# A change to a kernel

A Trainium2 kernel in raw Bass. Each change is traced through the code before it is run; then its result is given, and at the end why.

## The inputs

From the reference program:

~~~python
D_MODEL = 1024
BATCH = 1
SEQ = 512
DEPTH = 1
CHUNK = 64
Q_BLOCK = 128
ROPE_THETA = 500000.0
NORM_EPS = 1e-6
A_HEADS = 8
A_HEAD_DIM = 64
IDX_HEADS = 8
IDX_DIM = 64
TOPK_KEYS = 256
B_HEADS = 4
B_QK_DIM = 64
B_V_DIM = 2 * B_QK_DIM
ROT_DIM = A_HEAD_DIM // 4
N_EXPERTS = 32
TOP_EXPERTS = 4
D_EXPERT = 1024
SWIGLU_LIMIT = 7.0
SWIGLU_ALPHA = 1.702
MOE_BLOCK = 128
SPLITS = (A_HEADS * A_HEAD_DIM,
          A_HEAD_DIM,
          A_HEAD_DIM,
          IDX_HEADS * IDX_DIM,
          IDX_DIM,
          IDX_HEADS,
          B_HEADS * 2 * B_QK_DIM,
          B_HEADS * 2 * B_QK_DIM,
          B_HEADS * B_V_DIM)
D_IN = sum(SPLITS)
SPLIT_OFFSETS = np.cumsum(SPLITS)[:-1].tolist()
D_MIX = A_HEADS * A_HEAD_DIM + B_HEADS * B_V_DIM
kernel_name = 'hybrid_dsa_diffattn_moe_block'
_drawn_inputs = setup_inputs
def setup_inputs(seed: int = 0) -> dict:
    key = jax.random.key(seed)
    ks = jax.random.split(key, 24)
    f32 = jnp.float32
    L = DEPTH
    nrm = lambda k, shape, scale: jax.random.normal(k, shape, f32) * scale
    gain = lambda k, shape: 1.0 + 0.02 * jax.random.normal(k, shape, f32)
    x = jax.random.normal(ks[0], (BATCH, SEQ, D_MODEL), f32)
    offsets = jax.random.randint(ks[1], (BATCH, 1), 0, 4096) * CHUNK
    positions = (offsets + jnp.arange(SEQ)[None, :]).astype(jnp.int32)
    return {
        'x': x,
        'positions': positions,
        'g_attn': gain(ks[2], (L, D_MODEL)),
        'w_in': nrm(ks[3], (L, D_MODEL, D_IN), D_MODEL ** -0.5),
        'g_qa': gain(ks[4], (L, A_HEAD_DIM)),
        'g_ka': gain(ks[5], (L, A_HEAD_DIM)),
        'g_idx_k': gain(ks[6], (L, IDX_DIM)),
        'lambda_q1': nrm(ks[7], (L, B_QK_DIM), 0.1),
        'lambda_k1': nrm(ks[8], (L, B_QK_DIM), 0.1),
        'lambda_q2': nrm(ks[9], (L, B_QK_DIM), 0.1),
        'lambda_k2': nrm(ks[10], (L, B_QK_DIM), 0.1),
        'g_qb': gain(ks[11], (L, B_QK_DIM)),
        'g_kb': gain(ks[12], (L, B_QK_DIM)),
        'g_subln': gain(ks[13], (L, B_V_DIM)),
        'w_o': nrm(ks[14], (L, D_MIX, D_MODEL), D_MIX ** -0.5),
        'g_ffn': gain(ks[15], (L, D_MODEL)),
        'w_router': nrm(ks[16], (L, D_MODEL, N_EXPERTS), D_MODEL ** -0.5),
        'b_router': nrm(ks[17], (L, N_EXPERTS), 0.01),
        'w_gu': nrm(ks[18], (L, N_EXPERTS, D_MODEL, 2 * D_EXPERT), D_MODEL ** -0.5),
        'b_gu': nrm(ks[19], (L, N_EXPERTS, 2 * D_EXPERT), 0.02),
        'w_down': nrm(ks[20], (L, N_EXPERTS, D_EXPERT, D_MODEL), D_EXPERT ** -0.5),
        'b_down': nrm(ks[21], (L, N_EXPERTS, D_MODEL), 0.02),
    }
def setup_inputs(seed=0):
    import zlib
    import numpy as np
    out = dict(_drawn_inputs(seed))
    spreads = {}
    factors = {'g_qa': 4.275,
     'g_ka': 6.712,
     'lambda_k2': 12.84,
     'b_gu': 5.723,
     'b_down': 6.583,
     'b_router': 3.193,
     'g_kb': 2.79}
    for name, (base, spread) in spreads.items():
        noise = np.random.default_rng([zlib.crc32(name.encode()), seed]).standard_normal(out[name].shape)
        drawn = base * np.exp(spread * noise) if base else spread * noise
        out[name] = __import__('jax').numpy.asarray(drawn.astype(out[name].dtype))
    for name, factor in factors.items():
        out[name] = (out[name] * factor).astype(out[name].dtype)
    return out
~~~

## The kernel

This version passes the check below. Parts that the changes do not touch are left out, as marked.

~~~python
import math
from contextlib import ExitStack
import numpy as np
import concourse.bass as bass
from concourse import mybir
ALU = mybir.AluOpType
ACT = mybir.ActivationFunctionType
AX = mybir.AxisListType
F32 = mybir.dt.float32
F32R = mybir.dt.float32r
BF16 = mybir.dt.bfloat16
I32 = mybir.dt.int32
U32 = mybir.dt.uint32
P = 128
SEQ, D = 512, 1024
T = SEQ // P
KD = D // P
CHUNK = 64
ROPE_THETA = 500000.0
EPS = 1e-6
HA, HI, HB, HD = 8, 8, 4, 64
ROT = HD // 4
HALF = ROT // 2
TOPK = min(256, SEQ // 4)
E, TOPE, DE = 32, 4, 1024
LIMIT, ALPHA = 7.0, 1.702
LAM_INIT = 0.8 - 0.6 * math.exp(0.0)
FAR = 2 ** 14
INV_FREQ = np.array([ROPE_THETA ** (-j / ROT) for j in range(0, ROT, 2)]).astype(np.float32)
ROUND_BY = 1.5 * 2.0 ** 23
TWO_PI = (201 / 32, 253 / 128 * 2.0 ** -10, 2 * math.pi - 201 / 32 - 253 / 128 * 2.0 ** -10)
PI_BELOW = 3.1415925
MASKED = -1e30
TAKEN = -3e38
O_AQ, O_AK, O_AV, O_IQ = 0, 512, 576, 640
O_IK, O_IW, O_BQ, O_BK, O_BV = 1152, 1216, 1224, 1736, 2248
CHUNKS = [("iq", [(O_IQ, 512)]), ("kvi", [(O_IK, 72), (O_AK, 128)]), ("aq", [(O_AQ, 512)]),
          ("bq", [(O_BQ, 512)]), ("bk", [(O_BK, 512)]), ("bv", [(O_BV, 512)])]
CH = {c[0]: i for i, c in enumerate(CHUNKS)}
C_IW, C_AV = 64, 136
WO = len(CHUNKS)
WIDTH = [sum(n for _, n in c[1]) for c in CHUNKS] + [512, 512]
ITEMS = [(c, t) for c in range(len(CHUNKS)) for t in range(T) if not (CHUNKS[c][0] == "iq" and t == 0)]
ITEM_NO = {it: u for u, it in enumerate(ITEMS)}
ROUNDS_TOPK = TOPK // 8
PARTS = 4
ATTEND_AT = {14: 2, 15: 2, 16: 2, 17: 2, 18: 3, 19: 3, 20: 3, 21: 3, 22: 4}
def has_heads(u):
    return CHUNKS[ITEMS[u][0]][0] != "bv"
def keys_of(t):
    return P * (t + 1)
def unit(n):
    if n < 16:
        return n // 8, 8 + n % 8
    if n < 32:
        return (n - 16) // 8, n % 8
    return n // 16, n % 16
UNITS = 16 * T
NO = {unit(n): n for n in range(UNITS)}
def product_of(n):
    if not 0 <= n < UNITS:
        return None
    t, j = unit(n)
    if j < 8:
        return ("B", t, j // 2) if j % 2 else None
    return ("A", t, j - 8)
LATE = {13: [("mix_a", 0)], 21: [("mix_a", 1)],
        30: [("mix_b", 0)], 32: [("mix_scale", 0), ("turn_y", 0, 0)], 33: [("turn_y", 0, 1)],
        36: [("mix_b", 1)], 38: [("mix_scale", 1)], 43: [("turn_y", 1, 0), ("turn_y", 1, 1)],
        44: [("mix_b", 2)], 46: [("mix_scale", 2)], 51: [("mix_a", 2)], 53: [("turn_y", 2, 1), ("turn_y", 2, 0)],
        59: [("mix_b", 3)], 61: [("mix_scale", 3)], 63: [("turn_y", 3, 1)], 66: [("mix_a", 3)], 67: [("turn_y", 3, 0)]}
for _t, _n in enumerate((34, 44, 54, 64)):
    for _k in range(KD):
        LATE.setdefault(_n + _k, []).append(("out_proj", _t, _k))
    for _d, _kind in ((8, "post"), (9, "turn_x1"), (9, "post_mean"), (10, "post_norm"), (11, "route")):
        LATE.setdefault(_n + _d, []).append((_kind, _t))
LATE[67].reverse()
def make_plan():
    pieces = list(range(4 * (WO + 2)))
    plan = []
    for k in range(0, KD, 2):
        m = pieces.pop(0)
        plan += [("turn_h", k), ("turn_h", k + 1), ("w_hi", m), ("w_lo", m)]
    plan += [("setup",)]
    scores = [("iscore", t, h) for t in range(1, T) for h in range(HI)]
    search = [("topk", t, r) for t in range(1, T) for r in range(ROUNDS_TOPK)]
    def next_search(n):
        for _ in range(n):
            if search and ("iscore", search[0][1], HI - 1) in plan:
                plan.append(search.pop(0))
    def lower():
        split = [st[1] for st in plan if st[0] == "w_lo"]
        ready = [st[1] for st in plan if st[0] == "w_hi" and st[1] not in split]
        if plan[-1][0] == "w_hi":
            ready = ready[:-1]
        plan.extend(("w_lo", m) for m in ready[:1])
    def attend(n):
        if n == UNITS + 5:
            plan.append(("biases",))
        if n < UNITS:
            t, j = unit(n)
            if t >= 1 and n in (8, 16 * t + 7):
                while search and search[0][1] <= t:
                    plan.append(search.pop(0))
                plan.append(("mask", t))
            plan.append(("score", n))
        if product_of(n - 1) and product_of(n - 1)[0] == "B":
            plan.append(("combine", product_of(n - 1)))
        if n >= 24:
            if pieces:
                plan.append(("w_hi", pieces.pop(0)))
            lower()
        if n >= 32:
            next_search(1)
        if product_of(n - 2):
            plan.append(("turn_p", product_of(n - 2)))
        if product_of(n - 3):
            plan.append(("values", product_of(n - 3)))
        plan.extend(LATE.get(n, []))
    attended = list(range(max(LATE) + 1))
    n_items = len(ITEMS)
    first_kv = ITEM_NO[(CH["kvi"], 0)]
    for s in range(n_items + 3):
        def back(d, keep=lambda name: name != "bv"):
            u = s - d
            return [u] if 0 <= u < n_items and keep(CHUNKS[ITEMS[u][0]][0]) else []
        def all_of(kind, us):
            for u in us:
                plan.append((kind, u))
        def not_bk(name):
            return name not in ("bk", "bv")
        def only_bk(name):
            return name == "bk"
        fill = ATTEND_AT.get(s, 0)
        all_of("square", back(1))
        for q in range(PARTS):
            if s < n_items:
                plan.append(("proj", s, q))
            if s >= first_kv + 5 and scores and ("turn_heads", first_kv + scores[0][1]) in plan:
                plan.append(scores.pop(0))
            if q < fill:
                attend(attended.pop(0))
            if q == 0:
                now = []
                while s < n_items and pieces and pieces[0] <= 4 * ITEMS[s][0] + 4 + ITEMS[s][1] \
                        and pieces[0] < 4 * WO:
                    now.append(pieces.pop(0))
                if s < n_items and pieces[0] // 4 == WO and ITEMS[s] == (CH["bv"], pieces[0] % 4 + 1):
                    now.append(pieces.pop(0))
                all_of("w_hi", now)
                all_of("sums", back(1))
            if q == 1:
                all_of("turn_heads", back(3, not_bk) + back(4, only_bk))
                all_of("heads_hi", back(2, not_bk))
                all_of("w_lo", now)
            if q == 2:
                all_of("heads_hi", back(3, only_bk))
                all_of("norm", back(1))
                all_of("heads_lo", back(2, not_bk))
            if q == 3:
                all_of("heads_lo", back(3, only_bk))
                all_of("rope", back(1))
            if s < n_items and q < (1 if s < 14 else 3 if s < 18 else 2 if s == 18 else 4):
                next_search(1)
    while attended:
        attend(attended.pop(0))
    return plan
PLAN = make_plan()
def number(kinds, count=lambda st: 1):
    at, out = 0, {}
    for st in PLAN:
        if st[0] in kinds:
            out[st] = at
            at += count(st)
    out["all"] = at
    return out
def turns_in(st):
    if st[0] == "turn_heads":
        name = CHUNKS[ITEMS[st[1]][0]][0]
        return {"iq": 2, "aq": 2, "bq": 2, "kvi": 1, "bk": 4}[name]
    return {"turn_h": 1, "turn_p": 1, "turn_y": 1, "turn_x1": 2, "route": 1}[st[0]]
TURN = number(("turn_h", "turn_heads", "turn_p", "turn_y", "turn_x1", "route"), turns_in)
SPLIT = number(("turn_h", "turn_y"), turns_in)
SCORE = number(("iscore", "score"))
PROD = number(("turn_p",))
COMBO = number(("combine",))
REL_PRODS = 2 * HA + HB
HEADED = [u for u in range(len(ITEMS)) if has_heads(u)]
NORMED = [u for u in HEADED if CHUNKS[ITEMS[u][0]][0] != "iq"]
N_TOPK_SCORES = HI * (T - 1)
NG, ND = KD, KD // 2
NCH = NG + ND
PER_ROUND = NCH * E
RAW, HL = 8, 4
LEAD = 2
SIG_TOP = 1.0 / (1.0 + math.exp(-ALPHA * LIMIT))
DENSE_AT = [(0, 3), (0, 5), (1, 1), (1, 3)]
ROUNDS = SEQ // P
def build(nc, x, positions, g_attn, w_in, g_qa, g_ka, g_idx_k, lambda_q1, lambda_k1,
          lambda_q2, lambda_k2, g_qb, g_kb, g_subln, w_o, g_ffn, w_router, b_router,
          w_gu, b_gu, w_down, b_down, out):
    with ExitStack() as ctx:
        at = {"free": 16512}
        def place(name, shape, dt, offset=None):
            size = int(np.prod(shape[1:])) * mybir.dt.size(dt)
            size = -(-size // 32) * 32
            if offset is None:
                offset = at["free"]
                at["free"] += size
            return nc.alloc_sbuf_tensor_at(name, shape, dt, offset=offset).ap()
        def sem(name):
            return ctx.enter_context(nc.semaphore(name))
        base = at["free"]
        W0 = place("W0", [P, 2, KD, 512], F32R)
        QA = place("QA", [P, HA, SEQ], F32R)
        W1 = place("W1", [P, 2, KD, 512], F32R)
        HT = place("HT", [P, 2, KD, SEQ], F32R)
        QB = place("QB", [P, 2 * HB, SEQ], F32R)
        KAI = place("KAI", [P, 2, 2, SEQ], F32R)
        stk = place("stk", [P, 2, 8, P], F32R)
        WR = place("WR", [P, 4, 1024], F32)
        VB = place("VB", [P, T, 512], F32)
        VA = place("VA", [P, T, HD], F32)
        raw = place("raw", [P, 4, 512], F32)
        sq = place("sq", [P, 2, 512], F32)
        work = [None] + [place(f"work{t}", [P, keys_of(t)], F32) for t in range(1, T)]
        rel = place("rel", [P, 2, SEQ], F32)
        maskA = [None] + [place(f"maskA{t}", [P, keys_of(t)], BF16) for t in range(1, T)]
        yA = place("yA", [P, 2, 512], F32)
        kept = at["free"]
        xs = place("xs", [P, T, D], F32, offset=base + 32768)
        squares = place("squares", [P, T, D], F32, offset=base + 49152)
        KB = W0
        IQ = QB
        Ew = raw
        PT = sq
        y = WR[:, 0, :]
        def yA_of(t):
            return yA[:, t, :] if t < 2 else y[:, 0:512]
        def yB_of(t):
            return y[:, 0:512] if t == 1 else y[:, 512:1024]
        def heads_yB(t):
            return yB_of(t).rearrange("p (h d) -> p h d", h=HB)
        def y_block(t, k):
            return yA_of(t)[:, k * P:(k + 1) * P] if k < 4 else yB_of(t)[:, (k - 4) * P:(k - 3) * P]
        xres = WR[:, 1, :]
# ... lines 247 to 250 left out
        GF = rel.rearrange("p a b -> p (a b)")
# ... lines 252 to 274 left out
        ident = place("ident", [P, P], F32)
        identb = place("identb", [P, P], BF16)
        causal = place("causal", [P, P], BF16)
        gcol = place("gcol", [P, KD], F32)
# ... lines 279 to 296 left out
        xroot = place("xroot", [P, T], F32)
        iw = place("iw", [P, T, HI], F32)
        top = place("top", [P, 8], F32)
        nmax = place("nmax", [P, 2, 16], F32)
# ... lines 301 to 315 left out
        tri = place("tri", [P, P], BF16)
        ones = place("ones", [P, P], BF16)
        tokf = place("tokf", [P, 1], F32)
        tokg = place("tokg", [P, T, E + 1, 5], BF16)
# ... lines 320 to 328 left out
        ps = ctx.enter_context(nc.psum_tensor("ps", [P, 8, 512], F32))
        S_BANK, TP_BANK, ACC, OB, OA = 0, 2, 4, 6, 7
        GU, DN, TP = 0, 4, 6
        hd = nc.dram_tensor("h_rows", (SEQ, D), F32).ap()
# ... lines 333 to 366 left out
        mask_ok = sem("mask_ok")
# ... lines 368 to 429 left out
        def rows_of(t):
            return slice(t * P, (t + 1) * P)
        def bc(row):
            return row[0].partition_broadcast(P)
# ... lines 434 to 442 left out
        SMALL = 16 * len(small)
        def name_of(u):
            return CHUNKS[ITEMS[u][0]][0]
        def wbuf(c):
            return {WO: HT, WO + 1: W1}.get(c, (W0, W1)[c % 2])
        def part_of(m):
            c, q = m // 4, m % 4
            return wbuf(c)[:, :, :, rows_of(q)] if c == WO else wbuf(c)[:, :, 2 * q:2 * q + 2, 0:WIDTH[c]]
        def split_w_lo(eng, m):
            b = part_of(m)
            eng.wait_ge(w_hi, m + 1)
            eng.tensor_tensor(b[:, 1], piece(m), b[:, 0].bitcast(F32), ALU.subtract).then_inc(w_lo, 1)
        def wait_wbuf(eng, m):
            c = m // 4
            if c == WO:
                eng.wait_ge(projected, ITEM_NO[(CH["bv"], m % 4)] + 1)
            elif c == WO + 1:
                eng.wait_ge(projected, len(ITEMS))
            elif c >= 2:
                eng.wait_ge(projected, ITEM_NO[(c - 2, T - 1)] + 1)
        def piece(m):
            if m // 4 == WO:
                return WR[:, m % 4, :].rearrange("p (k n) -> p k n", k=KD)
            n = WIDTH[m // 4]
            return WR[:, m % 4, 0:2 * n].rearrange("p (k n) -> p k n", k=2)
        def wait_piece(eng, m):
            eng.wait_ge(piece_in[m % 4], 16 * sum(len(CHUNKS[j // 4][1]) if j // 4 < WO else 1
                                                  for j in range(m % 4, m + 1, 4)))
        def heads_of(u):
            r = raw[:, u % 4, :]
            if name_of(u) == "kvi":
                return 2, r[:, 0:144].rearrange("p (h d) -> p h d", h=2)[:, :, 0:HD]
            return 8, r.rearrange("p (h d) -> p h d", h=8)
        def is_key(u):
            return name_of(u) in ("kvi", "bk")
        def gain_of(u):
            if name_of(u) == "kvi":
                return gh[:, 3:5, :]
            return gh[:, 2:3, :].to_broadcast([P, 8, HD])
        def rope_tables(u):
            t = ITEMS[u][1]
            if name_of(u) in ("aq", "bq"):
                n = ("aq", "bq").index(name_of(u))
                return gtab[:, n, 0, t, :], gtab[:, n, 1, t, :]
            return cosr[:, t, :], sinr[:, t, :]
        def wait_raw(eng, u):
            v = u - 4
            if v >= 0 and has_heads(v):
                eng.wait_ge(heads_lo, HEADED.index(v) + 1)
        def wait_stack(eng, u):
            k = HEADED.index(u)
            last = k - 1 if is_key(u) or (k and is_key(HEADED[k - 1])) else k - 2
            if last >= 0:
                st = ("turn_heads", HEADED[last])
                eng.wait_ge(turned, TURN[st] + turns_in(st))
        def turned_heads(u, j):
            t = ITEMS[u][1]
            cols = rows_of(t)
            slot = HEADED.index(u) % 2
            name = name_of(u)
            if name == "kvi":
                return ([stk[:, c, h, :] for h in range(2) for c in range(2)], KAI[:, :, :, cols])
            if name == "bk":
                return ([stk[:, j // 2, 4 * (j % 2) + h, :] for h in range(4)],
                        KB[:, j // 2, :, :][:, 4 * (j % 2):4 * (j % 2) + 4, cols])
            dst = {"iq": IQ, "aq": QA, "bq": QB}[name]
            return [stk[:, slot, 4 * j + h, :] for h in range(4)], dst[:, 4 * j:4 * j + 4, cols]
        def tbank(g):
            return ps[:, TP_BANK + g % 2, :]
        def wait_bank(eng, g):
            if g >= 2:
                eng.wait_ge(turn_read[g % 2], g // 2)
        def wait_turns(eng, g):
            eng.wait_ge(turn_read[0], (g + 1) // 2)
            eng.wait_ge(turn_read[1], g // 2)
        def through(st):
            return TURN[st] + turns_in(st)
        def last_unit(pr):
            kind, t, h = pr
            return NO[(t, 2 * h + 1 if kind == "B" else 8 + h)]
        def e_of(n):
            if n < 16:
                return rel[:, 0, 256 * (n % 2):256 * (n % 2) + 256]
            return rel[:, 0, rows_of(n % 4)] if n < 24 else Ew[:, n % 4, :]
        def pt_of(st):
            i = PROD[st]
            return rel[:, 1, 256 * (i % 2):256 * (i % 2) + 256] if i < REL_PRODS else PT[:, i % 2, :]
        def e_in(pr):
            n = last_unit(pr)
            return e_of(n - 1 if pr[0] == "B" else n)
        def exp_no(n):
            return SCORE[("score", n)] + 1
        def combo_no(pr):
            return COMBO[("combine", pr)] + 1
        def values_no(which, t, h):
            return PROD[("turn_p", (which, t, h))] + 1
        def pv_bank(which, t):
            return OA if (which, t) in (("A", 0), ("B", 0), ("B", 2), ("B", 3)) else OB
        def is0(r):
            return isinstance(r, int) and r == 0
        def after(eng, s, value):
            if not (isinstance(value, int) and value <= 0):
                eng.wait_ge(s, value)
        def chunk_no(e, c):
            if c < NG:
                return c if e == 0 else NCH * e - ND + c
            return NCH * e + c + (2 * ND if e < E - 1 else 0)
        def chunks():
            for i in range(E + 1):
                for c in range(NG if i < E else 0):
                    yield i, c
                for c in range(NG, NCH if i else NG):
                    yield i - 1, c
        def done(r, e, c):
            return PER_ROUND * r + chunk_no(e, c) + 1
        def chunk_src(e, c):
            if c < NG:
                return w_gu[0, e, c * P:(c + 1) * P, :]
            return w_down[0, e].rearrange("(q j p) n -> q p j n", q=ND, j=2)[c - NG]
        def slot_ps(j):
            return ps[:, DN + j if j < 2 else TP + 1, 0:1]
        def gates_ps(j):
            return ps[:, DN + j if j < 2 else TP, 0:3]
        def a_of(e):
            return xT if e == E - 1 else aT
        def dn_bank(e):
            return GU if e == E - 1 else DN
        found_ps = ps[:, TP, 0:5]
        def load_chunk(eng, r, e, c):
            n = chunk_no(e, c)
            w = wraw[n % RAW]
            after(eng, chunk_lo, PER_ROUND * r + n - RAW + 1)
            eng.dma_start(w if c < NG else w.rearrange("p (j n) -> p j n", j=2), chunk_src(e, c)) \
               .then_inc(landed[n % RAW], 16)
        def split_hi(act, r, e, c):
            n = chunk_no(e, c)
            act.wait_ge(landed[n % RAW], 16 * (PER_ROUND // RAW * r + n // RAW + 1))
            after(act, chunk_used, PER_ROUND * r + n - HL + 1)
            act.activation(whl[:, n % HL, 0, :], wraw[n % RAW], ACT.Copy).then_inc(chunk_hi, 1)
        def split_lo(eng, r, e, c):
            n = chunk_no(e, c)
            eng.wait_ge(chunk_hi, done(r, e, c))
            eng.tensor_tensor(whl[:, n % HL, 1, :], wraw[n % RAW], whl[:, n % HL, 0, :].bitcast(F32),
                              ALU.subtract).then_inc(chunk_lo, 1)
        def more_rounds(eng, one_round):
            eng.wait_ge(counted, 1)
            most = eng.value_load(cnt[0:1, 0:1], min_val=0, max_val=SEQ)
            with eng.Fori(1, ROUNDS) as r:
                with eng.If(most > r * P):
                    one_round(r)
                eng.nop()
        block = ctx.enter_context(nc.Block())
        @block.sync
        def _(sp):
            for t in range(T):
                sp.dma_start(xs[:, t, :], x[0, rows_of(t), :]).then_inc(x_in[t], 16)
            for m in range(4 * (WO + 2)):
# ... lines 600 to 613 left out
                if m == 3:
                    for dst, row in small:
                        sp.dma_start(dst, row, allow_slow_non_contiguous=True).then_inc(small_in, 16)
            sp.wait_ge(values_ok, values_no("B", 0, HB - 1))
            sp.dma_start(GF, bc(g_ffn)).then_inc(gf_in, 16)
# ... lines 619 to 637 left out
            def stream(r):
                for e, c in chunks():
                    if not is0(r) or chunk_no(e, c) >= RAW:
                        load_chunk(sp, r, e, c)
# ... lines 642 to 647 left out
            def link(ins):
                steps[0] += 1
                ins.then_inc(pool_step, 1)
                pool.wait_ge(pool_step, steps[0])
# ... lines 652 to 702 left out
            def gather(r, j):
                pool.wait_ge(idx_ok, E * r + j + 1)
                after(pool, xT_ps, 2 * E * r + 2 * max(j - 1, 0))
                if not is0(r):
                    pool.tensor_tensor(passed[:, j:j + 1], zero, zero, ALU.add).then_inc(passed_ok, 1)
                pool.indirect_dma_start(xg[j % 2], None, hd, bass.IndirectOffsetOnAxis(ap=idx[:, j:j + 1], axis=0),
                                        bounds_check=SEQ - 1, oob_is_err=False).then_inc(gathered[j % 2], 16)
            def scatter(r, e):
                pool.wait_ge(yrow_ok, T + E * r + e + 1)
                pool.wait_ge(scattered, 16 * (T + E * r + e))
                if not is0(r):
                    pool.tensor_tensor(passed[:, E + e:E + e + 1], zero, zero, ALU.add).then_inc(passed_ok, 1)
                pool.indirect_dma_start(out[0], bass.IndirectOffsetOnAxis(ap=idx[:, e:e + 1], axis=0),
                                        ysb, None, bounds_check=SEQ - 1, oob_is_err=False,
                                        compute_op=ALU.add).then_inc(scattered, 16)
            def add_dense(t):
                pool.wait_ge(yrow_ok, t + 1)
                after(pool, scattered, 16 * t)
                pool.dma_start(out[0, rows_of(t), :], ysb, accum_op=ALU.add).then_inc(scattered, 16)
# ... lines 722 to 743 left out
        def _(act):
# ... lines 745 to 752 left out
            for st in PLAN:
# ... lines 754 to 774 left out
                elif kind == "proj" and st[2] == PARTS - 1:
# ... lines 776 to 782 left out
                    act.activation(dst, ps[:, ACC + u % 2, 0:n], ACT.Copy,
                                   scale=xroot[:, ITEMS[u][1]:ITEMS[u][1] + 1]).then_inc(raw_ok, 1)
                elif kind == "heads_hi":
                    u = st[1]
# ... lines 787 to 796 left out
                elif kind == "turn_heads":
                    u = st[1]
                    if name_of(u) == "bq":
                        act.wait_ge(score_ps, N_TOPK_SCORES)
                    if name_of(u) == "bk":
                        act.wait_ge(projected, ITEM_NO[(CH["bk"], T - 1)] + 1)
# ... lines 803 to 817 left out
                elif kind == "score":
# ... lines 819 to 822 left out
                    if n < 2:
                        act.wait_ge(rel_used, N_TOPK_SCORES)
                    elif n < 16:
                        act.wait_ge(turned, TURN[("turn_p", product_of(n - 2))] + 1)
                    elif n < 20:
                        act.wait_ge(turned, TURN[("turn_p", product_of(14 + (n - 16) // 2))] + 1)
                    elif 24 <= n < 28:
                        act.wait_ge(heads_lo, len(HEADED))
                    elif unit(n - 4)[1] < 8 and n % 2:
                        act.wait_ge(combined, combo_no(product_of(n - 4)))
                    else:
                        pr = product_of(n - 4) or product_of(n - 3)
                        act.wait_ge(turned, TURN[("turn_p", pr)] + 1)
                    if t >= 2 and j == 0:
                        act.wait_ge(rl_ok, t - 1)
# ... lines 838 to 842 left out
                elif kind == "turn_p":
                    i, g, w = PROD[st], TURN[st], keys_of(st[1][1])
                    if REL_PRODS <= i < REL_PRODS + 2:
                        act.wait_ge(summed, len(NORMED))
                    act.wait_ge(turned, g + 1)
                    if i >= 2:
# ... lines 849 to 911 left out
            def slots(r, j):
                after(act, gate_ps, E * r + j - 1)
                after(act, slots_ok, E * r + j)
                for t in range(T):
                    ins = act.activation(ohd[:, t, :], iota, ACT.Abs, bias=rank[:, t, j:j + 1], scale=-1.0)
                ins.then_inc(ohd_ok, 1)
                act.wait_ge(ohd_ok, (E - 2) * r + j - 1)
                act.activation(oh[:, j % 2], ohd, ACT.Relu, bias=1.0, scale=-1.0).then_inc(slots_ok, 1)
            def pick_gu(r, e):
                after(act, bias_mm, E * r + e)
                act.activation(sel_gu, pick[:, e:e + 1].to_broadcast([P, P]), ACT.Copy).then_inc(pick_ok, 1)
            def turn_g_hi():
                act.wait_ge(gT_ps, 1)
                act.activation(gT[:, 0, :], ps[0:2 * E, TP, :], ACT.Copy).then_inc(gT_hi, 1)
            def dense_rows(t):
                act.wait_ge(dense_ps, t + 1)
                after(act, scattered, 16 * t)
                act.activation(ysb.rearrange("p (a n) -> p a n", a=2), ps[:, DN:DN + 2, :], ACT.Copy) \
                   .then_inc(yrow_ok, 1)
            def turn_x_hi(r, j):
                after(act, chunk_used, PER_ROUND * r if j == 0 else done(r, j - 1, NG - 1))
                for b in range(2):
                    act.wait_ge(xT_ps, 2 * E * r + 2 * j + b + 1)
                    act.activation(xT[:, 0, 4 * b:4 * b + 4, :],
                                   ps[:, TP + b, :].rearrange("p (k n) -> p k n", k=4), ACT.Copy) \
                       .then_inc(xT_hi, 1)
            def turn_a_hi(r, e):
                if e == E - 1:
                    act.wait_ge(chunk_used, done(r, e, NG - 1))
                else:
                    after(act, chunk_used, PER_ROUND * r if e == 0 else done(r, e - 1, NCH - 1))
                for b in range(2):
                    act.wait_ge(aT_ps, 2 * E * r + 2 * e + b + 1)
                    act.activation(a_of(e)[:, 0, 4 * b:4 * b + 4, :],
                                   ps[:, TP + b, :].rearrange("p (k n) -> p k n", k=4), ACT.Copy) \
                       .then_inc(aT_hi, 1)
            def sigmoid(r, e):
                act.wait_ge(chunk_used, done(r, e, NG - 1))
                after(act, act_ok, E * r + e)
                act.activation(acts[:, 0, :].rearrange("p (a n) -> p a n", a=2), ps[:, GU:GU + 2, :], ACT.Sigmoid,
                               scale=ALPHA).then_inc(sig_ok, 1)
            def y_rows(r, e):
                act.wait_ge(chunk_used, done(r, e, NCH - 1))
                act.wait_ge(gslot_ok, E * r + e + 1)
                act.wait_ge(scattered, 16 * (T + E * r + e))
                act.activation(ysb.rearrange("p (a n) -> p a n", a=2), ps[:, dn_bank(e):dn_bank(e) + 2, :], ACT.Copy,
                               scale=gslot[:, e:e + 1]).then_inc(yrow_ok, 1)
# ... lines 959 to 1008 left out
        def _(dve):
            steps = [0]
            def link(ins):
                steps[0] += 1
                ins.then_inc(dve_step, 1)
                dve.wait_ge(dve_step, steps[0])
            dve.wait_ge(x_sum, T)
            dve.tensor_scalar(ss[:, 4, 0:T], ss[:, 3, 0:T], 1.0 / D, EPS, ALU.mult, ALU.add).then_inc(x_mean, 1)
            for st in PLAN:
# ... lines 1018 to 1056 left out
                elif kind == "rope":
                    u = st[1]
                    n, view = heads_of(u)
                    if u in NORMED:
                        dve.wait_ge(scaled, NORMED.index(u) + 1)
                    else:
                        dve.wait_ge(raw_ok, u + 1)
                    def over_heads(table):
                        return table.unsqueeze(1).to_broadcast([P, n, table.shape[-1]])
# ... lines 1066 to 1107 left out
                elif kind == "mask":
                    t = st[1]
                    dve.tensor_scalar(maskA[t], work[t], TAKEN / 2, MASKED, ALU.is_gt, ALU.mult).then_inc(mask_ok, 1)
                elif kind == "score":
                    n, v = st[1], SCORE[st]
# ... lines 1113 to 1116 left out
                    dve.tensor_reduce(nmax[:, t % 2, j:j + 1], ps[:, S_BANK + v % 2, 0:keys_of(t)], AX.X,
                                      ALU.max, negate=True).then_inc(max_ok, 1)
                elif kind == "combine":
                    _, t, h = pr = st[1]
# ... lines 1121 to 1190 left out
                        def over_rows(g):
                            return g.unsqueeze(1).to_broadcast([P, T, g.shape[-1]])
# ... lines 1193 to 1253 left out
            link(dve.scalar_tensor_tensor(out=kef, in0=ps[:, TP + 1, 0:T * E].rearrange("p (t e) -> p t e", t=T),
                                          scalar=1.0, in1=selm, op0=ALU.add, op1=ALU.mult))
            dve.tensor_scalar(rank[:, :, 0:E], kef, -1.0, None, ALU.add).then_inc(routed, 1)
            def most_rows():
                link(dve.tensor_reduce(cmax, ps[:, TP + 1, T * E:(T + 1) * E], AX.X, ALU.max))
                dve.tensor_copy(cnt, cmax).then_inc(counted, 1)
            def spread_gates():
# ... lines 1261 to 1264 left out
                link(dve.tensor_tensor(one.rearrange("p t k e -> p (t k) e"),
                                       iota[:, 0:E].unsqueeze(1).to_broadcast([P, T * TOPE, E]),
                                       idxf.rearrange("p t k -> p (t k)").unsqueeze(2)
                                       .to_broadcast([P, T * TOPE, E]), ALU.is_equal))
                link(dve.tensor_tensor(onek.rearrange("p t k e -> p (t k) e"),
                                       one.rearrange("p t k e -> p (t k) e"),
                                       gate.rearrange("p t k -> p (t k)").unsqueeze(2)
                                       .to_broadcast([P, T * TOPE, E]), ALU.mult))
                link(dve.tensor_reduce(gden, onek.rearrange("p t k e -> p t e k"), AX.X, ALU.add))
                dve.tensor_copy(gdup, gden.unsqueeze(2).to_broadcast([P, T, 2, E])).then_inc(gdup_ok, 1)
                dve.wait_ge(gdup_ok, 1)
                for n in range(3):
# ... lines 1277 to 1282 left out
            def first_slots(r, j):
                if j == 0 and is0(r):
                    dve.wait_ge(routed, 1)
                elif j == 0:
                    dve.wait_ge(round_step, r)
                for t in range(T):
                    ins = dve.tensor_scalar(oh[:, j, t, :], iota, rank[:, t, j:j + 1], None, ALU.is_equal)
                ins.then_inc(slots_ok, 1)
            def slot_rows(r, j):
                if j < 2:
                    dve.wait_ge(idx_ps, 2 * r + j + 1)
                    dve.tensor_scalar(idx[:, j:j + 1], slot_ps(j), float(FAR), None, ALU.add) \
                       .then_inc(idx_ok, 1)
                else:
                    dve.wait_ge(gate_ps, E * r + j + 1)
                    dve.tensor_scalar(idx[:, j:j + 1], found_ps[:, 3:4], found_ps[:, 4:5], float(FAR), ALU.add, ALU.add) \
                       .then_inc(idx_ok, 1)
            def slot_gates(r, j):
                dve.wait_ge(gate_ps, E * r + j + 1)
                dve.tensor_reduce(gslot[:, j:j + 1], gates_ps(j) if j < 2 else found_ps[:, 0:3], AX.X, ALU.add) \
                   .then_inc(gslot_ok, 1)
            def turn_x_lo(r, j):
                for b in range(2):
                    dve.wait_ge(xT_hi, 2 * E * r + 2 * j + b + 1)
                    dve.tensor_tensor(xT[:, 1, 4 * b:4 * b + 4, :],
                                      ps[:, TP + b, :].rearrange("p (k n) -> p k n", k=4),
                                      xT[:, 0, 4 * b:4 * b + 4, :].bitcast(F32), ALU.subtract) \
                       .then_inc(xT_lo, 1)
            def turn_g_lo():
                dve.wait_ge(gT_hi, 1)
                dve.tensor_tensor(gT[:, 1, :], ps[0:2 * E, TP, :], gT[:, 0, :].bitcast(F32),
                                  ALU.subtract).then_inc(gT_lo, 1)
            def turn_a_lo(r, e):
                for b in range(2):
                    dve.wait_ge(aT_hi, 2 * E * r + 2 * e + b + 1)
                    dve.tensor_tensor(a_of(e)[:, 1, 4 * b:4 * b + 4, :],
                                      ps[:, TP + b, :].rearrange("p (k n) -> p k n", k=4),
                                      a_of(e)[:, 0, 4 * b:4 * b + 4, :].bitcast(F32), ALU.subtract) \
                       .then_inc(aT_lo, 1)
            def lin(r, e):
                dve.wait_ge(chunk_used, done(r, e, NG - 1))
                dve.tensor_scalar(acts[:, 1, :].rearrange("p (a n) -> p a n", a=2), ps[:, GU + 2:GU + 4, :],
                                  LIMIT + 1.0, 1.0 - LIMIT, ALU.min, ALU.max).then_inc(lin_ok, 1)
            def activate(r, e):
                dve.wait_ge(sig_ok, E * r + e + 1)
                dve.wait_ge(lin_ok, E * r + e + 1)
                dve.scalar_tensor_tensor(out=acts[:, 1, :], in0=acts[:, 0, :], scalar=SIG_TOP, in1=acts[:, 1, :],
                                         op0=ALU.min, op1=ALU.mult).then_inc(prod_ok, 1)
                dve.wait_ge(prod_ok, E * r + e + 1)
                after(dve, aT_ps, 2 * E * r + 2 * e)
                dve.scalar_tensor_tensor(out=acts[:, 2, :].rearrange("p (a n) -> p a n", a=2),
                                         in0=ps[:, GU:GU + 2, :], scalar=LIMIT,
                                         in1=acts[:, 1, :].rearrange("p (a n) -> p a n", a=2),
                                         op0=ALU.min, op1=ALU.mult).then_inc(act_ok, 1)
            def dve_round(r):
                if not is0(r):
                    dve.wait_ge(gate_ps, E * r)
                    dve.wait_ge(scattered, 16 * (T + E * r))
                    dve.tensor_scalar(iota, iota, float(P), None, ALU.add).then_inc(round_step, 1)
                first_slots(r, 0)
                first_slots(r, 1)
# ... lines 1344 to 1374 left out
                    lin(r, i)
                    if i + 1 < E:
                        turn_x_lo(r, i + 1)
                    activate(r, i)
                    split_lo(dve, r, i - 1, NCH - 1)
                split_lo(dve, r, E - 1, NG)
                split_lo(dve, r, E - 1, NG + 1)
                turn_a_lo(r, E - 1)
                split_lo(dve, r, E - 1, NG + 2)
                split_lo(dve, r, E - 1, NG + 3)
            dve_round(0)
            more_rounds(dve, dve_round)
        @block.tensor
        def _(pe):
            def three(dst, a, b, k_first, k_last):
                pe.matmul(dst, a[0], b[0], start=k_first, stop=False)
                pe.matmul(dst, a[0], b[1], start=False, stop=False)
                return pe.matmul(dst, a[1], b[0], start=False, stop=k_last)
            def turn(g, sources):
                wait_bank(pe, g)
                for j, s_ in enumerate(sources):
                    ins = pe.transpose(tbank(g)[:, j * P:(j + 1) * P], s_, ident)
                ins.then_inc(turned, 1)
            pe.wait_ge(const, 1)
            for t in range(T):
                pe.wait_ge(x_in[t], 16)
            for st in PLAN:
                kind = st[0]
                if kind == "turn_h":
                    turn(TURN[st], [xs[:, t, st[1] * P:(st[1] + 1) * P] for t in range(T)])
                elif kind == "proj":
                    _, u, part = st
                    c, t = ITEMS[u]
                    if u == 0 and part == 0:
                        wait_turns(pe, KD)
                    if u >= 2 and part == 0:
                        pe.wait_ge(raw_ok, u - 1)
# ... lines 1412 to 1419 left out
                elif kind == "turn_heads":
                    u = st[1]
                    pe.wait_ge(heads_lo, HEADED.index(u) + 1)
                    for j in range(turns_in(st)):
                        turn(TURN[st] + j, [s_.bitcast(F32) for s_ in turned_heads(u, j)[0]])
                elif kind == "iscore":
                    _, t, h = st
                    v, w = SCORE[st], keys_of(t)
                    if h == 0:
                        wait_turns(pe, through(("turn_heads", ITEM_NO[(CH["kvi"], t)])))
                    if v >= 2:
                        pe.wait_ge(score_read, v - 1)
                    dst = ps[:, S_BANK + v % 2, 0:w]
                    pe.matmul(dst, IQ[:, h, rows_of(t)], KAI[:, 0, 0, 0:w], start=True, stop=False)
                    pe.matmul(dst, IQ[:, h, rows_of(t)], KAI[:, 0, 1, 0:w], start=False, stop=True) \
                      .then_inc(score_ps, 1)
                elif kind == "score":
                    n, v = st[1], SCORE[st]
                    t, j = unit(n)
                    w = keys_of(t)
                    if j % 8 == 0:
                        wait_turns(pe, through(("turn_heads", ITEM_NO[(CH["bk" if j == 0 else "aq"], t)])))
                    pe.wait_ge(score_read, v - 1)
                    dst = ps[:, S_BANK + v % 2, 0:w]
                    if j < 8:
                        q, keys = QB[:, j, rows_of(t)], [KB[:, a, j, 0:w] for a in range(2)]
                    else:
                        q, keys = QA[:, j - 8, rows_of(t)], [KAI[:, 1, a, 0:w] for a in range(2)]
                    pe.matmul(dst, q, keys[0], start=True, stop=False)
                    if j < 8 or t == 0:
                        pe.matmul(dst[:, w - P:w], identb, causal, start=False, stop=False)
                    else:
                        if j == 8:
                            pe.wait_ge(mask_ok, t)
                        pe.matmul(dst, identb, maskA[t], start=False, stop=False)
                    pe.matmul(dst, q, keys[1], start=False, stop=True).then_inc(score_ps, 1)
                elif kind == "turn_p":
                    pr = st[1]
                    if pr[0] == "B":
                        pe.wait_ge(combined, combo_no(pr))
                    else:
                        pe.wait_ge(score_read, exp_no(last_unit(pr)))
                    turn(TURN[st], [e_in(pr)[:, rows_of(b)] for b in range(pr[1] + 1)])
                elif kind == "values":
                    pr = st[1]
                    which, t, h = pr
                    i, g = PROD[("turn_p", pr)], TURN[("turn_p", pr)]
                    pe.wait_ge(turn_read[g % 2], g // 2 + 1)
                    if which == "B" and h == 0:
                        pe.wait_ge(raw_ok, ITEM_NO[(CH["bv"], t)] + 1)
                        if t < 2:
                            pe.wait_ge(y_ok, t + 1)
                        else:
                            pe.wait_ge(yb_ok, 2 * t - 3)
                    if which == "A" and h == 0 and t >= 2:
                        if t == 2:
                            pe.wait_ge(yb_ok, 2)
                        else:
                            pe.wait_ge(y_ok, 3)
                    for b in range(t + 1):
                        if which == "B":
                            dst, val = ps[:, pv_bank("B", t), h * P:(h + 1) * P], VB[:, b, h * P:(h + 1) * P]
                        else:
                            dst, val = ps[:, pv_bank(which, t), h * HD:(h + 1) * HD], VA[:, b, :]
                        ins = pe.matmul(dst, pt_of(("turn_p", pr))[:, rows_of(b)], val, start=(b == 0), stop=(b == t))
                    ins.then_inc(values_ok, 1)
                elif kind == "turn_y":
                    _, t, j = st
                    pe.wait_ge(yb_ok if j else y_ok, t + 1)
                    turn(TURN[st], [y_block(t, 4 * j + k) for k in range(4)])
                elif kind == "out_proj":
                    _, t, i = st
# ... lines 1492 to 1503 left out
                elif kind == "turn_x1":
                    t = st[1]
                    pe.wait_ge(x1_ok, t + 1)
                    for j in range(2):
                        turn(TURN[st] + j, [x1[:, (4 * j + k) * P:(4 * j + k + 1) * P] for k in range(4)])
                elif kind == "route":
                    t = st[1]
                    wait_turns(pe, through(("turn_x1", t)))
                    pe.wait_ge(wrt_ok, 1)
                    g = TURN[st]
                    wait_bank(pe, g)
                    for k in range(KD):
# ... lines 1516 to 1519 left out
            for t in range(T):
                dst = ps[:, TP + 1, t * E:(t + 1) * E]
                for b in range(t):
                    pe.matmul(dst, ones, selb[:, b, :], start=(b == 0), stop=False)
                pe.matmul(dst, tri, selb[:, t, :], start=(t == 0), stop=True)
            for b in range(T):
                ins = pe.matmul(ps[:, TP + 1, T * E:(T + 1) * E], ones, selb[:, b, :], start=(b == 0),
                                stop=(b == T - 1))
            ins.then_inc(rank_ps, 1)
            def find(r, j):
                pe.wait_ge(slots_ok, E * r + j + 1)
                dst = slot_ps(j)
                for t in range(T):
                    pe.matmul(dst, oh[:, j % 2, t, :], tokg[:, t, j, 3:4], start=(t == 0), stop=False)
                    ins = pe.matmul(dst, oh[:, j % 2, t, :], tokg[:, t, j, 4:5], start=False,
                                    stop=(t == T - 1))
                ins.then_inc(idx_ps, 1)
            def find_gates(r, j):
                if is0(r) and j == 0:
                    pe.wait_ge(gates_ok, 1)
                for t in range(T):
                    ins = pe.matmul(gates_ps(j), oh[:, j % 2, t, :], tokg[:, t, j, 0:3],
                                    start=(t == 0), stop=(t == T - 1))
                ins.then_inc(gate_ps, 1)
            def find_both(r, j):
                pe.wait_ge(slots_ok, E * r + j + 1)
                for t in range(T):
                    ins = pe.matmul(found_ps, oh[:, j % 2, t, :], tokg[:, t, j, :],
                                    start=(t == 0), stop=(t == T - 1))
                ins.then_inc(gate_ps, 1)
            def turn_x(r, j):
                if j:
                    pe.wait_ge(gslot_ok, E * r + min(j + 2, E))
                after(pe, aT_lo, 2 * E * r + 2 * max(j - 1, 0))
                pe.wait_ge(gathered[j % 2], 16 * (E // 2 * r + j // 2 + 1))
                for b in range(2):
                    for k in range(4):
                        ins = pe.transpose(ps[:, TP + b, k * P:(k + 1) * P],
                                           xg[j % 2][:, (4 * b + k) * P:(4 * b + k + 1) * P], ident)
                    ins.then_inc(xT_ps, 1)
            def turn_a(r, e):
                pe.wait_ge(act_ok, E * r + e + 1)
                for b in range(2):
                    for k in range(4):
                        ins = pe.transpose(ps[:, TP + b, k * P:(k + 1) * P],
                                           acts[:, 2, (4 * b + k) * P:(4 * b + k + 1) * P], ident)
                    ins.then_inc(aT_ps, 1)
            def turn_g():
                pe.wait_ge(gdup_ok, 1)
                for t in range(T):
                    ins = pe.transpose(ps[0:2 * E, TP, rows_of(t)], gdup[:, t].rearrange("p a e -> p (a e)"), ident)
                ins.then_inc(gT_ps, 1)
            def dense_bias(t):
                pe.wait_ge(gT_lo, 1)
                after(pe, yrow_ok, t)
                for q in range(2):
                    cols = slice(2 * DE + 512 * q, 2 * DE + 512 * q + 512)
                    for a in range(2):
                        ins = pe.matmul(ps[:, DN + q, :], gT[:, a, rows_of(t)], bgs[0:2 * E, cols],
                                        start=(a == 0), stop=(a == 1))
                ins.then_inc(dense_ps, 1)
            def chunk_products(r, e, c, a, banks):
                pe.wait_ge(chunk_lo, done(r, e, c))
                nj = len(a[0])
                w = whl[:, chunk_no(e, c) % HL].rearrange("p s (j n) -> p s j n", j=nj)
                last = c in (NG - 1, NCH - 1)
                for j in range(nj):
                    for n, (x_, b) in enumerate(((0, 0), (0, 1), (1, 0))):
                        for q, bank in enumerate(banks):
                            ins = pe.matmul(bank, a[x_][j], w[:, b, j, 512 * q:512 * q + 512],
                                            start=c == NG and j == 0 and n == 0,
                                            stop=last and j == nj - 1 and n == 2)
                ins.then_inc(chunk_used, 1)
            def gate_up_bias(r, i):
                banks = [ps[:, GU + q, :] for q in range(4)]
                pe.wait_ge(pick_ok, E * r + i + 1)
                after(pe, act_ok, E * r + i)
                for q, bank in enumerate(banks):
                    ins = pe.matmul(bank, sel_gu, bgs[:, 512 * q:512 * q + 512], start=True, stop=False)
                ins.then_inc(bias_mm, 1)
# ... lines 1600 to 1615 left out
            def down(r, e):
                banks = [ps[:, dn_bank(e) + q, :] for q in range(2)]
                if e == E - 1:
                    pe.wait_ge(act_ok, E * r + E)
                else:
                    pe.wait_ge(yrow_ok, T + E * r + e)
                pe.wait_ge(aT_lo, 2 * E * r + 2 * e + 2)
                for c in range(NG, NCH):
                    k = 2 * (c - NG)
                    chunk_products(r, e, c, [[a_of(e)[:, a, k + j, :] for j in range(2)] for a in range(2)], banks)
                    if e == E - 2 and c == NG + 1:
                        turn_a(r, E - 1)
# ... lines 1628 to 1654 left out
_INS = ['x', 'positions', 'g_attn', 'w_in', 'g_qa', 'g_ka', 'g_idx_k', 'lambda_q1', 'lambda_k1',
        'lambda_q2', 'lambda_k2', 'g_qb', 'g_kb', 'g_subln', 'w_o', 'g_ffn', 'w_router', 'b_router',
        'w_gu', 'b_gu', 'w_down', 'b_down']
_OUTS = [((1, SEQ, D), 'float32')]
def kernel(**inputs):
# ... lines 1660 to 1663 left out
    for name in _INS:
        a = np.ascontiguousarray(inputs[name])
        arrays[f"in_{name}_dram"] = a
        args.append(nc.dram_tensor(f"in_{name}_dram", a.shape, mybir.dt.from_np(a.dtype), kind="ExternalInput").ap())
    for i, (shape, dtype) in enumerate(_OUTS):
        dt = mybir.dt.from_np(np.dtype(dtype))
        args.append(nc.dram_tensor(f"out_{i}_dram", shape, dt, kind="ExternalOutput").ap())
# ... lines 1671 to 1674 left out
~~~

## The check

Each version is built for the chip and then run in the instruction-level simulator with its race detector on. The run must end, and the outputs must be finite and agree with the reference within bounds. A version can fail by a data race, a semaphore race, a deadlock, NaN or inf, wrong values, a read of memory that it has not written, or a refusal by the build. The simulator fills memory that was never written with NaN and refuses most reads of bytes that still belong to an earlier tile.

## Change 1, to the kernel above

~~~diff
--- before.py
+++ after.py
@@ -40,11 +40,12 @@
 C_IW, C_AV = 64, 136
 WO = len(CHUNKS)
 WIDTH = [sum(n for _, n in c[1]) for c in CHUNKS] + [512, 512]
-ITEMS = [(c, t) for c in range(len(CHUNKS)) for t in range(T) if not (CHUNKS[c][0] == "iq" and t == 0)]
+SEARCHED = [t for t in range(T) if P * (t + 1) > TOPK]
+ITEMS = [(c, t) for c in range(len(CHUNKS)) for t in range(T) if CHUNKS[c][0] != "iq" or t in SEARCHED]
 ITEM_NO = {it: u for u, it in enumerate(ITEMS)}
 ROUNDS_TOPK = TOPK // 8
 PARTS = 4
-ATTEND_AT = {14: 2, 15: 2, 16: 2, 17: 2, 18: 3, 19: 3, 20: 3, 21: 3, 22: 4}
+ATTEND_AT = {11: 1, 12: 2, 13: 2, 14: 2, 15: 2, 16: 2, 17: 3, 18: 3, 19: 3, 20: 4, 21: 4}
 def has_heads(u):
     return CHUNKS[ITEMS[u][0]][0] != "bv"
 def keys_of(t):
@@ -82,8 +83,8 @@
         m = pieces.pop(0)
         plan += [("turn_h", k), ("turn_h", k + 1), ("w_hi", m), ("w_lo", m)]
     plan += [("setup",)]
-    scores = [("iscore", t, h) for t in range(1, T) for h in range(HI)]
-    search = [("topk", t, r) for t in range(1, T) for r in range(ROUNDS_TOPK)]
+    scores = [("iscore", t, h) for t in SEARCHED for h in range(HI)]
+    search = [("topk", t, r) for t in SEARCHED for r in range(ROUNDS_TOPK)]
     def next_search(n):
         for _ in range(n):
             if search and ("iscore", search[0][1], HI - 1) in plan:
@@ -99,14 +100,14 @@
             plan.append(("biases",))
         if n < UNITS:
             t, j = unit(n)
-            if t >= 1 and n in (8, 16 * t + 7):
+            if t in SEARCHED and n == 16 * t + 7:
                 while search and search[0][1] <= t:
                     plan.append(search.pop(0))
                 plan.append(("mask", t))
             plan.append(("score", n))
         if product_of(n - 1) and product_of(n - 1)[0] == "B":
             plan.append(("combine", product_of(n - 1)))
-        if n >= 24:
+        if n >= first_split:
             if pieces:
                 plan.append(("w_hi", pieces.pop(0)))
             lower()
@@ -118,6 +119,7 @@
             plan.append(("values", product_of(n - 3)))
         plan.extend(LATE.get(n, []))
     attended = list(range(max(LATE) + 1))
+    first_split = sum(ATTEND_AT.values())
     n_items = len(ITEMS)
     first_kv = ITEM_NO[(CH["kvi"], 0)]
     for s in range(n_items + 3):
@@ -160,7 +162,7 @@
             if q == 3:
                 all_of("heads_lo", back(3, only_bk))
                 all_of("rope", back(1))
-            if s < n_items and q < (1 if s < 14 else 3 if s < 18 else 2 if s == 18 else 4):
+            if s < n_items and q < (1 if s < 10 else 2 if s < 13 else 3 if s < 17 else 4):
                 next_search(1)
     while attended:
         attend(attended.pop(0))
@@ -187,7 +189,7 @@
 REL_PRODS = 2 * HA + HB
 HEADED = [u for u in range(len(ITEMS)) if has_heads(u)]
 NORMED = [u for u in HEADED if CHUNKS[ITEMS[u][0]][0] != "iq"]
-N_TOPK_SCORES = HI * (T - 1)
+N_TOPK_SCORES = HI * len(SEARCHED)
 NG, ND = KD, KD // 2
 NCH = NG + ND
 PER_ROUND = NCH * E
@@ -223,9 +225,9 @@
         VA = place("VA", [P, T, HD], F32)
         raw = place("raw", [P, 4, 512], F32)
         sq = place("sq", [P, 2, 512], F32)
-        work = [None] + [place(f"work{t}", [P, keys_of(t)], F32) for t in range(1, T)]
+        work = {t: place(f"work{t}", [P, keys_of(t)], F32) for t in SEARCHED}
         rel = place("rel", [P, 2, SEQ], F32)
-        maskA = [None] + [place(f"maskA{t}", [P, keys_of(t)], BF16) for t in range(1, T)]
+        maskA = {t: place(f"maskA{t}", [P, keys_of(t)], BF16) for t in SEARCHED}
         yA = place("yA", [P, 2, 512], F32)
         kept = at["free"]
         xs = place("xs", [P, T, D], F32, offset=base + 32768)
@@ -1446,11 +1448,11 @@
                     else:
                         q, keys = QA[:, j - 8, rows_of(t)], [KAI[:, 1, a, 0:w] for a in range(2)]
                     pe.matmul(dst, q, keys[0], start=True, stop=False)
-                    if j < 8 or t == 0:
+                    if j < 8 or t not in SEARCHED:
                         pe.matmul(dst[:, w - P:w], identb, causal, start=False, stop=False)
                     else:
                         if j == 8:
-                            pe.wait_ge(mask_ok, t)
+                            pe.wait_ge(mask_ok, SEARCHED.index(t) + 1)
                         pe.matmul(dst, identb, maskA[t], start=False, stop=False)
                     pe.matmul(dst, q, keys[1], start=False, stop=True).then_inc(score_ps, 1)
                 elif kind == "turn_p":
~~~

### Trace

1. The hunks in order.
   - Constants: adds `SEARCHED`, filters `ITEMS` by it, and replaces `ATTEND_AT`.
   - `make_plan`: `scores` and `search` range over `SEARCHED`.
   - `attend`: the mask test becomes `t in SEARCHED and n == 16 * t + 7`, and the split test becomes `n >= first_split`.
   - `first_split = sum(ATTEND_AT.values())` is added.
   - The `next_search` thresholds inside the s loop change.
   - `N_TOPK_SCORES = HI * len(SEARCHED)`.
   - `work` and `maskA` become dicts.
   - PE `score`: the causal branch tests `t not in SEARCHED`, and the wait is `mask_ok >= SEARCHED.index(t) + 1`.

2. Value of `SEARCHED`. `TOPK = min(256, SEQ // 4)` is min(256, 128) = 128, and the diff leaves that line alone. `P * (t + 1) > 128` gives 128 > 128 false for t=0, and 256, 384, 512 true. So `SEARCHED` = [1, 2, 3].

3. Items. "iq" keeps t=1,2,3, as before. Item numbers are iq 0..2, kvi 3..6, aq 7..10, bq 11..14, bk 15..18, bv 19..22, so n_items = 23. `first_kv` = 3. `N_TOPK_SCORES` = 8 * 3 = 24. `ROUNDS_TOPK` is 16, so the search list has 48 entries. All of these equal the old values.

4. Buffers. `work` and `maskA` hold keys 1, 2, 3 with the same shapes and in the same placement order. Offsets and total space do not move. Indexing `work[t]` and `maskA[t]` by 1..3 works on a dict. This closes on `for t in SEARCHED`.

5. `first_split`. The new sum is 1 + 2*5 (steps 12..16) + 3*3 (17..19) + 4 + 4 = 28. The closure `attend` reads it only when called, after its assignment. Every fill is at most 4, which fits `q < fill` over four parts. Python builds the plan with no undefined name in the printed lines.

6. Where do the iscores land in the plan? The condition is `s >= first_kv + 5`, so s >= 8, at one per part q. For t=1, `("turn_heads", 4)` is emitted at s=7, so its 8 scores fill s=8 and 9. For t=2, turn_heads 5 is emitted at s=8, so its scores fill s=10 and 11. For t=3, turn_heads 6 is emitted at s=9, so its scores fill s=12 and 13. The 24th iscore is at s=13, q=3.

7. Where does the first attention score land? `ATTEND_AT` has 11: 1, so n=0 is appended at s=11, q=0. Within that part the order is proj, iscore, then attend. Iscores placed before it number 4*3 + 1 = 13. Hence `SCORE` gives v=0..12 to those iscores and v=13 to `("score", 0)`. The next iscore, at s=11 q=1, has v=14, and the one at q=2 has v=15. In the old table the first attention score came at s=14, after all 24 iscores. The new table interleaves them.

8. Can the ACT step of score 0 run at that place? ACT's printed lines are `if n < 2: act.wait_ge(rel_used, N_TOPK_SCORES)`, that is `rel_used >= 24`. The reason is memory: `e_of(0)` is `rel[:, 0, 0:256]`, the buffer `rel` that the index scores use. The increments of `rel_used` are in left-out lines. The constant 24 with 24 iscores in the passing kernel makes it one per iscore.

9. How many iscores can PE issue while ACT stands there? PE's iscore has `if v >= 2: pe.wait_ge(score_read, v - 1)`. For v=14 it needs `score_read >= 13`, met once v=0..12 have been read. For v=15 it needs `score_read >= 14`, which counts the read of v=13, attention score 0. That read is the exponential: `pe.wait_ge(score_read, exp_no(last_unit(pr)))` with `exp_no(n) = SCORE[...] + 1` shows that the exponent step of unit 0 brings the count to 14. ACT has not run it, since it is held at `rel_used >= 24`.

10. Could another engine lift `rel_used` to 24? At most 14 index products (v=0..12 and v=14) exist before PE halts at v=15. The remaining ten are later in PE's plan. ACT walks `PLAN` in order as well, so it cannot go past score 0 to treat later items. The Trainium skill's PSUM page says the ScalarE queue is strict FIFO, and the wait itself holds the sequencer. The cycle is closed: ACT at score 0 waits for `rel_used` 24, which needs iscores v >= 15, PE needs `score_read` 14 for those, and that needs ACT's score 0. It holds on every schedule.

11. The mask hunk. Which n emits `("mask", 1)`? `unit(8)` is (1, 8), but n=8 no longer appears in the test. For t=1 the test asks n == 23, and `unit(23)` is ((23-16)//8, 7) = (0, 7), so t is 0, not in `SEARCHED`. For t=2, n=39 gives unit (2, 7), so a mask is emitted. For t=3, n=55 gives (3, 7), so a mask is emitted. `("mask", 1)` is never planned.

12. Who then satisfies PE at n=8? There t=1, j=8, t is in `SEARCHED`, and the wait is `mask_ok >= 1`. The only `mask_ok` increments are now mask 2 (planned at n=39) and mask 3 (n=55). DVE would have to pass the steps of scores 8..38 first, and its `score` step reduces `ps[:, S_BANK + v % 2, ...]`, data that PE, stuck at n=8, has not produced. DVE's wait lines there are left out. `maskA[1]` also has no writer. This is a second stall, independent of the first, lying later in the plan (s=15).

13. Remaining hunks. ACT's bq turn waits `score_ps >= 24`. The bq turn comes at s=14, but by then the count would include attention scores such as v=13, so 24 no longer stands for 24 iscores exactly. After s=13 PE has issued 24 iscores plus 5 attention scores. By itself the weaker wait could let `QB`, which aliases `IQ`, be written early, but execution never gets there. The `next_search` thresholds only move topk items, still guarded by `("iscore", ..., HI - 1) in plan`.

14. Weighing. The index list is the same as before, because `TOPK` is 128, while the schedule and the mask position assume that t=1 needs no search. The earliest certain fault is the ACT/PE cycle at s=11 over `rel_used` and `score_read`. The missing mask for t=1 gives a further stall. The weakened bq wait lies behind the first and is only a doubt. The forecast is a deadlock.

Verdict before the run: it deadlocks (chance of passing: 2 in 100).

### Result

The version deadlocked.

~~~text
DeadlockException: Deadlock detected!
simulate(): machine quiescent with 37 timeline(s) still parked — deadlock:
  core 0 I-10176: parked on SemWait { wait: SyncWait { sync_type: semaphore, id: 139, ant_name: Some("score_read"), wait_mode: sem_ge_imm, wait_value: Some(15), wait_reg: None }, receive_overhead_ns: 7 }
  core 0 I-15336: parked on SemWait { wait: SyncWait { sync_type: semaphore, id: 139, ant_name: Some("score_read"), wait_mode: sem_ge_imm, wait_value: Some(14), wait_reg: None }, receive_overhead_ns: 29 }
  core 0 I-211: parked on SemWait { wait: SyncWait { sync_type: semaphore, id: 128, ant_name: Some("w_lo"), wait_mode: sem_ge_imm, wait_value: Some(17), wait_reg: None }, receive_overhead_ns: 0 }
[cut]
~~~

## Why change 1 failed

Another version passed the same check. Against the failing version (the hunks that bear on the fault; 7 others are left out):

~~~diff
--- before.py
+++ after.py
@@ -40,12 +40,11 @@
 C_IW, C_AV = 64, 136
 WO = len(CHUNKS)
 WIDTH = [sum(n for _, n in c[1]) for c in CHUNKS] + [512, 512]
-SEARCHED = [t for t in range(T) if P * (t + 1) > TOPK]
-ITEMS = [(c, t) for c in range(len(CHUNKS)) for t in range(T) if CHUNKS[c][0] != "iq" or t in SEARCHED]
+ITEMS = [(c, t) for c in range(len(CHUNKS)) for t in range(T) if not (CHUNKS[c][0] == "iq" and t == 0)]
 ITEM_NO = {it: u for u, it in enumerate(ITEMS)}
 ROUNDS_TOPK = TOPK // 8
 PARTS = 4
-ATTEND_AT = {11: 1, 12: 2, 13: 2, 14: 2, 15: 2, 16: 2, 17: 3, 18: 3, 19: 3, 20: 4, 21: 4}
+ATTEND_AT = {14: 2, 15: 2, 16: 2, 17: 2, 18: 3, 19: 3, 20: 3, 21: 3, 22: 4}
 def has_heads(u):
     return CHUNKS[ITEMS[u][0]][0] != "bv"
 def keys_of(t):
@@ -100,18 +99,18 @@
             plan.append(("biases",))
         if n < UNITS:
             t, j = unit(n)
-            if t in SEARCHED and n == 16 * t + 7:
+            if t >= 1 and n in (8, 16 * t + 7):
                 while search and search[0][1] <= t:
                     plan.append(search.pop(0))
                 plan.append(("mask", t))
             plan.append(("score", n))
         if product_of(n - 1) and product_of(n - 1)[0] == "B":
             plan.append(("combine", product_of(n - 1)))
-        if n >= first_split:
+        if n >= 24:
             if pieces:
                 plan.append(("w_hi", pieces.pop(0)))
             lower()
-        if n >= 32:
+        if n >= 32 and n % 2 == 0:
             next_search(1)
         if product_of(n - 2):
             plan.append(("turn_p", product_of(n - 2)))
~~~

The new `ATTEND_AT` begins at step 11, while the 24 index scores are planned one per part over steps 8 to 13. By part 0 of step 11, thirteen iscores stand ahead (v = 0 to 12), so attention unit 0 becomes v = 13. The iscores at parts 1 and 2 become v = 14 and 15.

For `n < 2` ScalarE runs `act.wait_ge(rel_used, N_TOPK_SCORES)`, which is 24. The tensor engine issues v = 14 but holds v = 15 at `pe.wait_ge(score_read, v - 1)`, which is 14. That count needs unit 0's exponential, which waits behind `rel_used`. Only 14 iscores can be issued, so 24 is never reached.

The message's parked wait for `score_read` 14 is likely this one. The wait for 15 is likely the consumer of v = 14. The increments of `rel_used` and ScalarE's reads are left out. The `w_lo` wait is likely downstream.

Restoring `ATTEND_AT` to start at 14 puts all 24 iscores first. That cures the cycle, and it is what protected the same waits in the passing kernel. The deciding rule comes from the code: a wait may not need work planned behind it that needs the waiter. These are real semaphore waits on in-order engines, so a chip would hang too (not run).

The trace in hindsight. The forecast was right. Steps 7 to 10 decided it, and their numbers recount correctly: v = 13 for unit 0, 14 iscores issued, `score_read` 14 for v = 15. The parked wait for 14 supports this. Step 8 rested on left-out increments of `rel_used`. The result settles the first stall only. The missing mask for t = 1 (steps 11 and 12) was never reached, and the passing version restores `n in (8, 16 * t + 7)`. Step 13's doubt about `QB` stays open. At 24 counts three iscores are still outstanding, but the bq transposes follow all iscores in the tensor engine's order, and ScalarE's remaining waits there are left out.

To carry over. When a schedule table moves the first step of a later phase earlier, list what is planned after that step and check whether its first wait still counts all of the earlier phase, such as `rel_used` at 24, while the earlier phase's remaining steps wait on it.
